# A change to a kernel

A Trainium2 kernel in raw Bass. Each change is traced through the code before it is run; then its result is given, and at the end why.

## The inputs

From the reference program:

~~~python
D_MODEL = 1024
BATCH = 1
SEQ = 256
DEPTH = 2
GRID_W = 64
CTX_LEN = 256
N_MOD = 9
D_FF = 2816
RMS_EPS = 1e-6
NEG_INF = -1e30
ROPE_THETA = 10000.0
N_MIX_GROUPS = 4
GROUP_W = D_MODEL // N_MIX_GROUPS
MIX_W = N_MIX_GROUPS * GROUP_W
MLA_HEADS = 4
MLA_NOPE = 64
MLA_ROPE = 32
MLA_V = GROUP_W // MLA_HEADS
MLA_Q_LORA = 256
MLA_KV_LORA = 128
MLA_QBLK = 128
NAT_HEADS = 4
NAT_HD = GROUP_W // NAT_HEADS
NAT_KR = 8
NAT_KC = 16
GDN_HEADS = 4
GDN_DK = 64
GDN_DV = GROUP_W // GDN_HEADS
GDN_CHUNK = 64
SSM_HEADS = 4
SSM_P = GROUP_W // SSM_HEADS
SSM_GROUPS = 2
SSM_STATE = 128
SSM_CHUNK = 128
CONV_K = 5
MLA_COLS = MLA_Q_LORA + MLA_KV_LORA + MLA_ROPE
NAT_COLS = 3 * GROUP_W
GDN_QK = GDN_HEADS * GDN_DK
GDN_QKV = 2 * GDN_QK + GDN_HEADS * GDN_DV
GDN_COLS = GDN_QKV + GROUP_W + 4 * GDN_HEADS
SSM_XBC = GROUP_W + 2 * SSM_GROUPS * SSM_STATE
SSM_COLS = GROUP_W + SSM_XBC + 2 * SSM_HEADS
IN_COLS = MLA_COLS + NAT_COLS + GDN_COLS + SSM_COLS
~~~

The reference program's inputs, by name, type and shape:

~~~text
x: float32 [1, 256, 1024]
c: float32 [1, 1024]
ctx: float32 [1, 256, 1024]
c_ctx: float32 [1024]
w_mod: float32 [2, 1024, 9216]
b_mod: float32 [2, 9216]
norm_g: float32 [2, 6, 1024]
ffn1_w1: float32 [2, 1024, 2816]
ffn1_w3: float32 [2, 1024, 2816]
ffn1_w2: float32 [2, 2816, 1024]
ffn2_w1: float32 [2, 1024, 2816]
ffn2_w3: float32 [2, 1024, 2816]
ffn2_w2: float32 [2, 2816, 1024]
w_in: float32 [2, 1024, 3256]
w_out: float32 [2, 1024, 1024]
mla_gq: float32 [2, 256]
mla_gkv: float32 [2, 128]
mla_wuq: float32 [2, 256, 384]
mla_wukv: float32 [2, 128, 512]
mla_gout: float32 [2, 256]
nat_rpb: float32 [2, 4, 15, 31]
nat_gout: float32 [2, 256]
gdn_conv_w: float32 [2, 5, 768]
gdn_a_log: float32 [2, 2, 4]
gdn_dt_bias: float32 [2, 2, 4]
gdn_gnorm: float32 [2, 64]
ssm_conv_w: float32 [2, 5, 768]
ssm_conv_b: float32 [2, 768]
ssm_a_log: float32 [2, 2, 4]
ssm_dt_bias: float32 [2, 2, 4]
ssm_d: float32 [2, 4]
ssm_gnorm: float32 [2, 256]
~~~

## The kernel

This version passes the check below. Parts that the changes do not touch are left out, as marked.

~~~python
from contextlib import ExitStack
import numpy as np
import concourse.bass as bass
from concourse import mybir
F32 = mybir.dt.float32
F32R = mybir.dt.float32r
ALU = mybir.AluOpType
ACT = mybir.ActivationFunctionType
AX = mybir.AxisListType.X
P = 128
RING = 4
SLOT = 8 * 272
# ... lines 13 to 15 left out
C_IDENT, C_ONES, C_TRI, C_NEG, C_HALF, C_NATM = 0, 128, 256, 512, 768, 896
# ... lines 17 to 23 left out
def constants(grid_w, window, theta, rope, lat):
    c = np.zeros((P, C_END), np.float32)
    j, i = np.arange(P)[:, None], np.arange(P)[None, :]
    c[:, C_IDENT:C_IDENT + P] = j == i
    c[:, C_ONES:C_ONES + P] = 1.0
    for d, keep in enumerate((j <= i, j >= i)):
        c[:, C_TRI + d * P:C_TRI + (d + 1) * P] = keep
        c[:, C_NEG + d * P:C_NEG + (d + 1) * P] = np.where(keep, 0.0, NEG)
# ... lines 32 to 53 left out
            c[64 + b, C_ROT + a] = -1.0
            c[64 + a, C_ROT + b] = 1.0
    c[:, C_DIR] = np.arange(P) % 32 < 16
    c[:, C_DIR + 1] = np.arange(P) % 32 >= 16
    for d in range(2):
        for level, s in enumerate(LEVELS):
            size = 1 << s
            same = (j // (2 * size)) == (i // (2 * size))
            lo, hi = (j // size) % 2 == 0, (i // size) % 2 == 1
            m = same & (lo & hi if d == 0 else ~lo & ~hi)
            at = C_LEV + (d * len(LEVELS) + level) * P
            c[:, at:at + P] = m
    return c
def trunk(nc, out, consts, x, c, ctx, c_ctx, w_mod, b_mod, norm_g, ffn1_w1, ffn1_w3, ffn1_w2,
          ffn2_w1, ffn2_w3, ffn2_w2, w_in, w_out, mla_gq, mla_gkv, mla_wuq, mla_wukv, mla_gout, nat_rpb,
          nat_gout, gdn_conv_w, gdn_a_log, gdn_dt_bias, gdn_gnorm, ssm_conv_w, ssm_conv_b, ssm_a_log,
          ssm_dt_bias, ssm_d, ssm_gnorm):
    LAYERS, D, _ = w_in.shape
    KC = D // P
    FF = ffn1_w1.shape[2]
    FB = FF // P
    LAT, CTX = x.shape[1], ctx.shape[1]
    T = LAT + CTX
    HALF = CTX
    assert LAT == CTX == 256 and D == 1024 and FF == 2816
    NMOD = w_mod.shape[2] // D
    NH = 4
    ROWS, RW = 4, 64
    NT = T // P
    MLA_SCALE, NAT_SCALE, GDN_SCALE = 96 ** -0.5, 64 ** -0.5, 64 ** -0.5
    PARTS = 2
    HB = FB // PARTS
    MOD_PIECES = NMOD * D // 256
    IN_PIECES = [[(1184, 256)], [(1440, 256)], [(1696, 256)], [(1952, 272)], [(2224, 256), (3248, 8)],
                 [(2480, 256)], [(2736, 256)], [(2992, 256)], [(0, 256)], [(256, 160)], [(416, 256)],
                 [(672, 256)], [(928, 256)]]
    IN_WIDTH = [sum(w for _, w in ranges) for ranges in IN_PIECES]
    OUT_PIECES = D // 256
    FFN_PIECES = [(f"{way}{part}", count) for part in range(PARTS) for way, count in (("up", HB), ("down", KC))]
    MOD_PLAN = {("start", 0): 8, ("ffn0", 0): 9, ("ffn1", 0): 3, ("gap0", 0): 3, ("mix", 0): 27, ("gap1", 0): 3,
                ("gap2", 0): 3, ("gap0", 1): 3, ("mix", 1): 13}
    assert sum(MOD_PLAN.values()) == LAYERS * MOD_PIECES
    stages = [(("start", 0), MOD_PLAN["start", 0], False)]
    MOD_AFTER = {("up0", 0, 0): ("ffn0", 0), ("up1", 0, 0): ("ffn1", 0)}
    GAP_BEFORE = {("in", 0): ("gap0", 0), ("up0", 0, 1): ("gap1", 0), ("up0", 1, 0): ("gap2", 0),
                  ("in", 1): ("gap0", 1)}
    for l in range(LAYERS):
        stages += [((name, l, 0), count, True) for name, count in FFN_PIECES]
        stages += [(("in", l), len(IN_PIECES), True), (("mix", l), MOD_PLAN["mix", l], False),
                   (("out", l), OUT_PIECES, True)]
        stages += [((name, l, 1), count, True) for name, count in FFN_PIECES]
    PIECES, SPLIT, SPLIT_PIECE = {}, [], []
    def next_piece(name, is_split):
        PIECES.setdefault(name, []).append(len(SPLIT))
        SPLIT.append(len(SPLIT_PIECE) if is_split else None)
        if is_split:
            SPLIT_PIECE.append(len(SPLIT) - 1)
    for name, count, is_split in stages:
        for j in range(count):
            next_piece(name, is_split)
            if name in MOD_AFTER and 1 <= j <= MOD_PLAN[MOD_AFTER[name]]:
                next_piece(MOD_AFTER[name], False)
            if name in GAP_BEFORE and j == 0:
                for _ in range(MOD_PLAN[GAP_BEFORE[name]]):
                    next_piece(GAP_BEFORE[name], False)
    MOD_FIRST, MOD_PIECE = {}, []
    for place, count in MOD_PLAN.items():
        MOD_FIRST[place] = len(MOD_PIECE)
        MOD_PIECE += PIECES[place]
    FIRST_PIECES = [PIECES[name][0] for name in PIECES if name[0] in ("up0", "in")]
    def ffn_mod(l, f, part, j):
        place = MOD_AFTER.get((f"up{part}", l, f))
        if place is None or not 1 <= j <= MOD_PLAN[place]:
            return None
        return MOD_FIRST[place] + j - 1
    es = ExitStack()
    with es:
        ARENA = 30336
        def sb(name, shape):
            return es.enter_context(nc.sbuf_tensor(name, shape, F32))
# ... lines 134 to 140 stand in the diff
        gpar = sb("gpar", [P, LAYERS, 36])
        modT = sb("modT", [P, LAYERS, NMOD * KC, 2])
        gpre = sb("gpre", [P, 3, KC, 2])
        gpost = sb("gpost", [P, 3, KC, 2])
        scT = sb("scT", [P, 2 * KC + 32])
        mod_row = sb("mod_row", [P, 256])
        epsc = sb("epsc", [P, 2])
        std = sb("std", [P, 64])
        rst = sb("rst", [P, 64])
        gates = sb("gates", [P, 12, NT, 16])
        small = sb("small", [P, 64])
        mlaw = sb("mlaw", [P, 2 * 384 + 512])
        ps = [es.enter_context(nc.psum_tensor(f"bank{b}", [P, 512], F32)) for b in range(8)]
        sems = {}
        def sem(name):
            if name not in sems:
                sems[name] = es.enter_context(nc.semaphore(name))
            return sems[name]
        ident = cst[:, C_IDENT:C_IDENT + P]
        ones = cst[:, C_ONES:C_ONES + P]
# ... lines 161 to 168 stand in the diff
            if len(shape) == 1:
                return v
            names = "abcd"[:len(shape)]
            return v.rearrange(f"p ({' '.join(names)}) -> p {' '.join(names)}",
                               **{k: s for k, s in zip(names, shape)})
        def rounded(name, at, *shape):
            return nc.alloc_sbuf_tensor_at(name, [P, *shape], F32R, offset=arena_at + 4 * at)
        uh, ul = rounded("uh", 0, KC, T), rounded("ul", 4096, KC, T)
        wh, wl = rounded("wh", 8192, 2, 2048), rounded("wl", 12288, 2, 2048)
        hh, hl = rounded("hh", 16384, HB, T), rounded("hl", 22016, HB, T)
        uTh, ul_in = rounded("uTh", ARENA, KC, T), rounded("ul_in", 15488, KC, T)
        wh_in, wl_in = rounded("wh_in", 19584, 2, SLOT), rounded("wl_in", 23936, 2, SLOT)
        sq = view(16384, KC, T)
        silu_t = view(27648, 2, T)
        sq_in, u_in = view(8192, KC, T), view(0, KC, T)
        ul_spare = view(7680, T)
        root, inverse = view(28160, P), view(28288, P)
        yacc = view(28672, T)
        convT = view(0, 12, T)
        zgG = view(6144, NT, 272)
        zgS = view(7232, NT, 264)
        nqkT = view(8288, 4, T)
        natv = view(10336, NT, 256)
        cT = view(11360, 3, T)
        krT = view(12896, T)
        qksq = view(28288, 4, T)
        qk_root = view(28288, T)
        csq = view(28800, 3, T)
        croot = view(28288, 2, P)
        CIN = 4
        cin = view(13408, CIN, 2, 260)
        mqT = view(13408, NH, T)
        mkT = view(15456, NH, T)
        mlav = view(17504, NT, 256)
        natb = uT[:, 0:4, :].rearrange("p (i b) (h n) -> p i (b h) n", i=2, h=2)
        att_o = uT[:, 4:8, :].rearrange("p (m b) (t n) -> p m (b t) n", m=2, t=2)
        rope_t = uT[:, 4:6, :].rearrange("p b (h n) -> p (b h) n", h=2)
        dec = view(18528, 2, 2, NH * P)
        prob = view(18528, 2, T)
        probT = view(19552, 2, T)
        AT = view(20576, 2, NT, NH * P)
        LT = view(24672, 2, NT, NH * P)
        lane_a = mlaw[:, 0:1024].rearrange("p (a b) -> p a b", a=32)
        lane_b = view(28768, 32, 32)
        lane_c = view(12384, 32, 32)
        lane_p = mlaw[:, 1024:1280]
        att_sq = view(29792, 256)
        UT = view(13408, 2, NT, NH * P)
        Tms = view(11360, 2, NH * P), view(18528, 2, NH * P)
        P1 = view(8288, 2, NH * P)
        XT = view(9312, 2, NH * P)
        k_tm = view(10336, NT, 256)
        b_tm = view(17504, NT, 256)
        v_tm = convT[:, 4:6, :].rearrange("p b (t n) -> p t b n", t=NT)
        x_tm = convT[:, 6:8, :].rearrange("p b (t n) -> p t b n", t=NT)
        o_tm = view(8288, NT, 256)
        y_tm = view(9312, NT, 256)
        sdec = view(19552, 2, NH * P)
        S_g = view(24672, 4, P)
        r_g = view(25184, 2, 256)
        vn_g = view(25696, 2, 256)
        kd_g = view(26208, 2, 256)
        tmp_g = view(26720, 2, 256)
        S_s = view(27232, 2, 256)
        tmp_s = view(27744, 2, 256)
        sc_s = uT[:, 4:6, :]
        xdt = uT[:, 6, :].rearrange("p (d n) -> p d n", d=2)
        xdc = uT[:, 7, :].rearrange("p (d n) -> p d n", d=2)
        fin_sq = view(20576, 2, NT, 256)
        xin = view(0, NT, D)
        prow = view(4096, LAYERS, 2, P)
        crow = view(4608, P)
        uTf = uT[:, :, :].rearrange("p k t -> p (k t)")
        HEAD_DMAS, PARAM_DMAS = 4, 1 + NT + LAYERS * 17
        START_EARLY = 8
        def rows(w):
            return w.rearrange("(k p) n -> p k n", p=P)
        weights_landed = [sem(f"weights_landed{s}") for s in range(RING)]
        met = sem("met")
        def meeting(eng):
# ... lines 249 to 377 left out
        def _(sp):
# ... lines 379 to 422 left out
            sp.dma_start(cst[:, 0:C_LEV], consts[:, 0:C_LEV]).then_inc(head_in, 16)
            sp.dma_start(cst[:, C_FLIP:C_END], consts[:, C_FLIP:C_END]).then_inc(head_in, 16)
# ... lines 425 to 453 left out
            sp.dma_start(cst[:, C_LEV:C_FLIP], consts[:, C_LEV:C_FLIP]).then_inc(params_in, 16)
# ... lines 455 to 495 left out
        def _(pe):
# ... lines 497 to 499 left out
            def setup():
                pe.wait_ge(params_in, 16 * PARAM_DMAS)
                pe.wait_ge(mod_copied, START_EARLY)
                for l in range(LAYERS):
                    for r, (at, n) in enumerate(((0, 120), (120, 76))):
                        last = pe.transpose(ps[0][:, l * 196 + at:l * 196 + at + n], prow[0:n, l, r, :],
                                            ident[0:n, 0:n])
                last.then_inc(setup_t, 1)
                for m in range(KC):
                    if m == 6:
                        pe.wait_ge(setup_copied, 1)
                    for t in range(NT):
                        last = pe.transpose(ps[(2 + m) % 8][:, t * P:(t + 1) * P],
                                            xin[:, t, m * P:(m + 1) * P], ident)
                    last.then_inc(setup_t, 1)
            def mod_turn(g, bank):
                pe.wait_ge(row_copied, g + 1)
                for b in range(2):
                    turned = pe.matmul(bank[:, 256 + 2 * b:258 + 2 * b], mod_row[:, b * P:(b + 1) * P],
                                       cst[:, C_SEL:C_SEL + 2], start=True, stop=True)
# ... lines 520 to 539 left out
            def spread(n, bank, hs):
                pe.wait_ge(inverse_ready, n + 1)
                at = quadrants(hs)
                for i in tiles_of(hs):
                    last = pe.matmul(bank[:, i * P:(i + 1) * P],
                                     cst[at, C_TILE + i:C_TILE + i + 1].to_broadcast([P - at.start, P]),
# ... lines 546 to 673 left out
            def qk_sums(l):
                pe.wait_ge(sem("qk_squared"), 4 * (l + 1))
                for b in range(4):
                    t0 = first_out(l) if b < 2 else 0
                    last = pe.matmul(ps[4][32 * b:32 * b + 32, t0:T], cst[:, C_PAIR:C_PAIR + 32], qksq[:, b, t0:T],
                                     start=True, stop=True)
                last.then_inc(sem("qk_sums"), 1)
            def qk_spread(l, b):
# ... lines 682 to 686 left out
                pe.matmul(ps[QK_BANKS[b]][:, t0:T], cst[at, C_SPREAD + (b % 2) * P:C_SPREAD + (b % 2 + 1) * P],
                          qk_root[at, t0:T], start=True, stop=True).then_inc(sem("qk_spread"), 1)
            def vx_turn(l, i):
# ... lines 690 to 692 left out
                for t in range(NT):
                    last = pe.transpose(ps[VX_BANKS[i]][:, t * P:(t + 1) * P], convT[:, 4 + i, t * P:(t + 1) * P], ident)
# ... lines 695 to 718 left out
            def c_spread(l):
                pe.wait_ge(sem("c_inverse"), l + 1)
                pe.wait_ge(sem("vx_copied"), 4 * (l + 1))
                for m in range(2):
                    for i in tiles_of(halves(l, m == 0)):
                        at = quadrants(halves(l, m == 0))
                        last = pe.matmul(ps[CSPREAD_BANKS[m]][:, i * P:(i + 1) * P],
                                         cst[at, C_TILE + i:C_TILE + i + 1].to_broadcast([P - at.start, P]),
# ... lines 727 to 756 left out
            def mla_rotate(l):
                rot = cst[64:96, C_ROT:C_ROT + 32]
# ... lines 759 to 797 left out
            def attention(l):
# ... lines 799 to 801 left out
                def scores(u):
                    mx, t, h = units[u]
                    if u >= 2:
                        pe.wait_ge(sem("att_exp"), u0 + u - 1)
                    n = keys(t) * P
                    bank = ps[u % 2]
                    if mx == 0:
                        q, k = mqT[0:96, h, t * P:(t + 1) * P], mkT[0:96, h, 0:n]
                    else:
                        at = slice(64 * (h % 2), 64 * (h % 2) + 64)
                        q, k = nqkT[at, h // 2, t * P:(t + 1) * P], nqkT[at, 2 + h // 2, 0:n]
                    biased = mx == 1 and t >= 2
                    if biased:
                        pe.wait_ge(sem("bias_masked"), l + 1)
                    last = pe.matmul(bank[:, 0:n], q, k, start=True, stop=not biased, skip_group_check=True)
                    if biased:
                        last = pe.matmul(bank[:, CTX:T], flip, natb[:, t - 2, h, :], start=False, stop=True,
                                         skip_group_check=True)
                    last.then_inc(sem("att_scores"), 1)
                def turn(u):
                    _, t, _ = units[u]
                    pe.wait_ge(sem("att_exp"), u0 + u + 1)
                    if u >= 2:
                        pe.wait_ge(sem("att_turned_copied"), u0 + u - 1)
                    for b in range(keys(t)):
                        last = pe.transpose(ps[2 + u % 2][:, b * P:(b + 1) * P],
                                            prob[:, u % 2, b * P:(b + 1) * P], ident)
                    last.then_inc(sem("att_turned"), 1)
                def weigh(u):
                    mx, t, h = units[u]
                    v = (mlav, natv)[mx]
                    pe.wait_ge(sem("att_turned_copied"), u0 + u + 1)
                    if u >= 2:
                        pe.wait_ge(sem("att_out"), u0 + u - 1)
                    for b in range(keys(t)):
                        last = pe.matmul(ps[4 + u % 2][:, 0:64], probT[:, u % 2, b * P:(b + 1) * P],
                                         v[:, b, h * 64:(h + 1) * 64], start=b == 0, stop=b == keys(t) - 1)
                    last.then_inc(sem("att_weighed"), 1)
                for u in range(len(units) + 2):
                    if u < len(units):
                        scores(u)
                    if 1 <= u <= len(units):
                        turn(u - 1)
                    if u >= 2:
                        weigh(u - 2)
                    if u and att_mod(l, u - 1) is not None:
                        mod_turn(att_mod(l, u - 1), ps[6])
                    if att_mod(l, u) is not None:
                        mod_product(att_mod(l, u), ps[6], att_mod(l, u))
            def att_turn(l, b):
                pe.wait_ge(sem("att_normed"), l + 1)
                if b >= 2:
                    pe.wait_ge(sem("att_turned_out"), 4 * l + b - 1)
                for t in tiles_of(halves(l, True)):
                    last = pe.transpose(ps[b % 2][:, t * P:(t + 1) * P],
                                        att_o[:, b // 2, t, (b % 2) * P:(b % 2 + 1) * P], ident)
                last.then_inc(sem("att_feature_major"), 1)
            def kb_turn(l, i):
                if i >= 2:
                    pe.wait_ge(sem("kb_copied"), 4 * l + i - 1)
                for t in range(NT):
                    last = pe.transpose(ps[i % 2][:, t * P:(t + 1) * P],
                                        convT[:, (8, 9, 2, 3)[i], t * P:(t + 1) * P], ident)
                last.then_inc(sem("kb_turned"), 1)
            def level_work(l, slot):
                if slot < 2:
                    for i in (2 * slot, 2 * slot + 1):
                        kb_turn(l, i)
                elif slot < 4:
                    if slot == 2:
                        pe.wait_ge(sem("kb_copied"), 4 * (l + 1))
                    for b in (2 * slot - 4, 2 * slot - 3):
                        att_turn(l, b)
            def level_mod_step(l, half):
                last, bank = level_mod(l, half - 1)
                if last is not None:
                    mod_turn(last, bank)
                if half == 8:
                    pe.wait_ge(sem("att_turned_out"), 4 * (l + 1))
                g, bank = level_mod(l, half)
# ... lines 882 to 889 stand in the diff
                    last = pe.matmul(bank[:, h * P:(h + 1) * P],
                                     gates[:, 5, t, c0:c0 + 1].to_broadcast([P, P]), tri(d),
                                     start=False, stop=h == NH - 1, skip_group_check=True)
                return last
            def levels(l):
                for t in range(NT):
                    w0 = (l * NT + t) * 2
                    for s in range(NLV):
                        c0 = w0 * NLV + 2 * s
                        for d in range(2):
                            if s == 0:
                                pe.wait_ge(sem("tu_set"), l * NT + t + 1)
                            else:
                                pe.wait_ge(sem("tu_done"), c0 - 2 + d + 1)
                            pe.wait_ge(sem("xt_ready"), c0 + d + 1)
                            for h in range(NH):
                                hs = slice(h * P, (h + 1) * P)
                                last = pe.matmul(ps[2 + d][:, hs], XT[:, d, hs], Tms[t % 2][:, d, hs],
                                                 start=True, stop=True)
                            last.then_inc(sem("p1_ready"), 1)
                        level_work(l, NLV * t + s)
                        level_mod_step(l, 2 * (NLV * t + s))
                        for d in range(2):
                            pe.wait_ge(sem("p1_copied"), c0 + d + 1)
                            if t and s == 0:
                                pe.wait_ge(sem("tu_done"), c0 - 2 + d + 1)
                            for h in range(NH):
                                hs = slice(h * P, (h + 1) * P)
                                if s < NLV - 1:
                                    pe.matmul(ps[4 + d][:, hs], UT[:, d, t, hs], P1[:, d, hs],
                                              start=True, stop=True)
                                last = pe.matmul(ps[6 + d][:, hs], P1[:, d, hs], UT[:, d, t, hs],
                                                 start=True, stop=True)
                            last.then_inc(sem("tu_ready"), 1)
                        level_mod_step(l, 2 * (NLV * t + s) + 1)
                level_mod_step(l, 2 * NLV * NT)
            def scan(l):
                for n in range(NT):
                    k = l * NT + n
                    ts = [tile_of(d, n) for d in range(2)]
                    if n:
                        pe.wait_ge(sem("sg_ready"), k)
                        for bank, blk in ((ps[0], 2), (ps[1], 0))[:1 if state_only(l, n) else 2]:
                            for d in range(2):
                                for i in range(2):
                                    last = pe.matmul(bank[:, (2 * d + i) * P:(2 * d + i + 1) * P],
                                                     convT[:, blk + i, ts[d] * P:(ts[d] + 1) * P],
                                                     S_g[:, 2 * d + i, :], start=True, stop=True)
                        last.then_inc(sem("ks_ready"), 1)
                    outputs = not state_only(l, n)
                    if n:
                        pe.wait_ge(sem("ss_ready"), k)
                    if outputs:
                        for d in range(2):
                            tk = slice(ts[d] * P, (ts[d] + 1) * P)
                            for g in range(2):
                                last = pe.matmul(ps[5][:, (2 * d + g) * P:(2 * d + g + 1) * P],
                                                 convT[:, 8 + g, tk], convT[:, 10 + g, tk], start=True, stop=True)
                        last.then_inc(sem("bc_ready"), 1)
                        for d in range(2):
                            decays(ps[6 + d], ts[d], d, 1).then_inc(sem("sgr_ready"), 1)
                    mods = mix_mods(l)[2][n]
                    mod_work(*mods, banks=(4,))
                    pe.wait_ge(sem("r_ready"), k + 1)
                    for d in range(2):
                        for h in range(NH):
                            last = pe.matmul(ps[2][:, d * 256 + h * 64:d * 256 + h * 64 + 64],
                                             UT[:, d, ts[d], h * P:(h + 1) * P],
                                             r_g[:, d, h * 64:(h + 1) * 64], start=True, stop=True)
                    last.then_inc(sem("vn_solved"), 1)
                    if outputs:
                        pe.wait_ge(sem("sc_ready"), outputs_before(l, n) + 1)
                    if n < NT - 1:
                        pe.wait_ge(sem("xd_ready"), (NT - 1) * l + n + 1)
                    else:
                        pe.wait_ge(sem("xdt_ready"), 4 * (k + 1))
                    for d in range(2 if outputs else 0):
                        for h in range(NH):
                            last = pe.matmul(ps[6][:, d * 256 + h * 64:d * 256 + h * 64 + 64],
                                             sc_s[:, d, h * P:(h + 1) * P], xdt[:, d, h * 64:(h + 1) * 64],
# ... lines 970 to 989 left out
                                                 AT[:, d, ts[d], h * P:(h + 1) * P], vn_g[:, d, hs],
                                                 start=True, stop=True)
                            at = 64 * (h % 2)
                            if n < NT - 1:
                                last = pe.matmul(ps[4][at:at + 64, (2 * d + h // 2) * 64:(2 * d + h // 2 + 1) * 64],
                                                 kd_g[:, d, hs], vn_g[:, d, hs], start=True, stop=True)
                    last.then_inc(sem("og_ready"), 1)
            def scan_out(l):
                pe.wait_ge(sem("ss_ready"), NT * (l + 1))
                pe.wait_ge(sem("sg_ready"), NT * (l + 1))
                pe.wait_ge(sem("scan_normed"), l + 1)
                for b, src in enumerate((o_tm, o_tm, y_tm, y_tm)):
                    for t in tiles_of(halves(l, True)):
                        last = pe.transpose(ps[b][:, t * P:(t + 1) * P],
                                            src[:, t, (b % 2) * P:(b % 2 + 1) * P], ident)
                    last.then_inc(sem("scan_feature_major"), 1)
            def out_proj(l, hs):
                t0 = HALF * hs[0]
                for m in range(KC):
                    j, b = divmod(m, 2)
                    split = SPLIT[PIECES["out", l][j]]
                    if b == 0:
                        pe.wait_ge(wl_ready, split + 1)
                    pe.wait_ge(y_copied, y_before(l, 1) + m - 1 + Y_CREDIT)
                    for k in range(KC):
                        if m == 0:
                            wait_low(pe, l, "out", k)
                        ws = slice(k * 256 + b * P, k * 256 + (b + 1) * P)
                        w_parts = wh[:, split % 2, ws], wl[:, split % 2, ws]
                        last = split_product(ps[Y_BANKS[b]][:, t0:T], w_parts, (uh[:, k, t0:T], ul[:, k, t0:T]),
                                             k == 0, k == KC - 1)
                    last.then_inc(y_mixed, 1)
                    if b == 1:
                        pe.drain().then_inc(pieces_done, 1)
            def store():
                for m in range(KC):
                    wait_x(pe, 3 * LAYERS - 1, m)
                for t in range(2):
                    for i in range(2):
                        for m in range(4):
                            last = pe.transpose(ps[2 * t + i][:, m * P:(m + 1) * P],
                                                xT[:, 4 * i + m, CTX + t * P:CTX + (t + 1) * P], ident)
                        last.then_inc(sem("out_turned"), 1)
            pe.wait_ge(head_in, 16 * HEAD_DMAS)
            pe.transpose(ps[1][:, 0:16], crow[0:16, :], ident[0:16, 0:16]).then_inc(cond_turned, 1)
            pe.wait_ge(cond_ready, 1)
            mod_work(0, START_EARLY, banks=(6, 0))
            setup()
            meet()
            mod_work(START_EARLY, MOD_PLAN["start", 0], banks=(6, 0))
            prenorm(0, 0)
            pe.wait_ge(mod_copied, MOD_PLAN["start", 0])
            for l in range(LAYERS):
                ffn(l, 0, pre_halves(l, 0))
                gap(l, 0)
                proj(l)
                meet()
                chunks(l)
                attention(l)
                levels(l)
                meet()
                scan(l)
                scan_out(l)
                meet()
                out_proj(l, post_halves(l, 1))
                gap(l, 1)
                ffn(l, 1, pre_halves(l, 2))
                gap(l, 2)
            store()
        @block.scalar
        def _(act):
            meet = meeting(act)
            link = linked(act, sem("act_link"))
            A = nc.scalar.activation
            def setup():
                act.wait_ge(params_in, 16 * PARAM_DMAS)
                act.wait_ge(sem("const_set"), 1)
                act.wait_ge(setup_t, 1)
                A(prm[:, :, :].rearrange("p l n -> p (l n)"), ps[0][:, 0:LAYERS * 196], ACT.Copy
                  ).then_inc(setup_copied, 1)
# ... lines 1070 to 1075 stand in the diff
                act.wait_ge(mods_done, g + 1)
                if g:
                    act.wait_ge(row_turned, g)
                A(mod_row[:, :], bank[:, 256:512], ACT.Copy).then_inc(row_copied, 1)
            def mod_column_out(g, bank):
                l, p = divmod(g, MOD_PIECES)
                act.wait_ge(row_turned, g + 1)
                A(modT[:, l, 2 * p:2 * p + 2, :], bank[:, 256:260].rearrange("p (b v) -> p b v", b=2),
                  ACT.Copy).then_inc(mod_copied, 1)
            def mod_work(first, last, banks=(6,)):
                def bank(g):
                    return ps[banks[(g - first) % len(banks)]]
                for g in range(first, last):
                    if g > first and len(banks) == 2:
                        mod_column_out(g - 1, bank(g - 1))
                    mod_row_out(g, bank(g))
                    if g == last - 1 or len(banks) == 1:
                        mod_column_out(g, bank(g))
            def round_piece(n, floats, high=wh):
                act.wait_ge(weights_landed[n % RING], 32 * (n // RING + 1))
                if SPLIT[n] >= 2:
                    act.wait_ge(pieces_done, SPLIT[n] - 1)
                A(high[:, SPLIT[n] % 2, 0:floats], ring[:, n % RING, 0:floats], ACT.Copy).then_inc(wh_ready, 1)
            def norm(n, bank, hs):
                act.wait_ge(sums_ready, n + 1)
                at = quadrants(hs)
                A(root[at, :], bank[at, 0:P], ACT.Sqrt, bias=epsc[at, 0:1], scale=1.0 / D).then_inc(rms_ready, 1)
            def gain(l, j, m, hs):
                q = 3 * l + j
                if m == 0:
                    act.wait_ge(post_ready, q + 1)
                act.wait_ge(y_sq, KC * q + m + 1)
                for h in hs:
                    y = uT[:, m, h * HALF:(h + 1) * HALF]
                    last = A(y, y, ACT.Copy, scale=gpost[:, j, m, h:h + 1])
                last.then_inc(y_gained, 1)
            def load_sqrt():
                A(small[:, 60:61], epsc[:, 0:1], ACT.Sqrt)
            def round_next(l, j):
                l2, j2 = after(l, j)
                if l2 == LAYERS:
                    return
                if j2 == 1:
                    act.wait_ge(pieces_done, SPLIT[PIECES["down1", l, 0][-1]] + 1)
                    round_piece(PIECES["in", l2][0], KC * IN_WIDTH[0], wh_in)
                else:
                    round_piece(PIECES["up0", l2, j2 // 2][0], 2048)
            def prenorm(l, j, second=(None, None), third=(None, None)):
                hs = pre_halves(l, j)
                t0 = HALF * hs[0]
                p = 3 * l + j
                u, high = (u_in, uTh) if j == 1 else (uT, uh)
                for m in range(KC):
                    if p:
                        wait_x(act, p - 1, m)
                    A(squares_of(j)[:, m, t0:T], xT[:, m, t0:T], ACT.Square).then_inc(x_squared, 1)
                    if m == 4 and second[0] is not None:
                        mod_row_out(*second)
                    if m == KC - 1 and second[0] is not None:
                        mod_column_out(*second)
                norm(6 * l + 2 * j, ps[PRE_BANK], hs)
                if third[0] is not None:
                    mod_row_out(*third)
                act.wait_ge(mod_ready, p + 1)
                for m in range(KC):
                    if 0 in hs:
                        act.wait_ge(x_scaled, 8 * p + m + 1)
                        A(u[:, m, 0:CTX], u[:, m, 0:CTX], ACT.Identity, scale=gpre[:, j, m, 0:1],
                          bias=modT[:, l, 3 * j * KC + m, 0:1]).then_inc(u_act, 1)
                    act.wait_ge(u_dve, 8 * p + m + 1)
                    if 0 in hs:
                        act.wait_ge(u_act, 8 * p + m + 1)
                    A(high[:, m, t0:T], u[:, m, t0:T], ACT.Copy).then_inc(uh_ready, 1)
                    if m == 1 and third[0] is not None:
                        mod_column_out(*third)
            def gap(l, j):
                first, second, third = gap_mods(l, j)
                hs = post_halves(l, j)
                if first[0] is not None:
                    mod_row_out(*first)
# ... lines 1156 to 1162 left out
            def ffn(l, f, hs):
                t0 = HALF * hs[0]
                i = 2 * l + f
                for part in range(PARTS):
                    up, down = PIECES[f"up{part}", l, f], PIECES[f"down{part}", l, f]
                    g0 = FB * i + HB * part
                    for j in range(HB):
# ... lines 1170 to 1177 left out
                        A(hh[:, j, t0:T], silu_t[:, j % 2, t0:T], ACT.Copy).then_inc(hh_ready, 1)
# ... lines 1179 to 1193 left out
            def proj(l):
# ... lines 1195 to 1206 left out
                for n, (kind, j, c0, w, (to, b)) in enumerate(UNITS):
# ... lines 1208 to 1227 left out
                    A(dst, src, ACT.Copy, scale=scale).then_inc(proj_copied, 1)
# ... lines 1229 to 1256 left out
            def vx_out(l, i):
                act.wait_ge(sem("vx_turned"), 4 * l + i + 1)
                A(convT[:, 4 + i, :], ps[VX_BANKS[i]][:, :], ACT.Copy).then_inc(sem("vx_copied"), 1)
# ... lines 1260 to 1282 left out
            def mla_q(l, h):
                t0 = first_out(l)
                act.wait_ge(sem("mla_q"), NH * l + h + 1)
                A(mqT[0:96, h, t0:T], ps[MLA_BANKS[h % 2]][0:96, t0:T], ACT.Copy, scale=MLA_SCALE
                  ).then_inc(sem("mla_q_copied"), 1)
            def mla_v(l, i):
                act.wait_ge(sem("mla_v"), 2 * l + i + 1)
                A(mlav[:, 2 * i:2 * i + 2, :], ps[MLA_BANKS[i]][:, :].rearrange("p (t n) -> p t n", t=2), ACT.Copy
                  ).then_inc(sem("mla_v_copied"), 1)
            def chunks(l):
# ... lines 1293 to 1304 left out
                for t in range(NT):
                    act.wait_ge(sem("lt_ready"), (l * NT + t) * 2 + 2)
                    for q in range(4):
                        o = slice(32 * q, 32 * q + 32)
                        at = lane_a[o, :, :].rearrange("p i (d t h) -> p d t h i", d=2, t=NT)
                        last = A(at[:, :, t], LT[o, :, t, :].rearrange("p d (h n) -> p d h n", h=NH)[:, :, :, o],
                                 ACT.Copy)
                    last.then_inc(sem("diag_copied"), 1)
            def attention(l):
# ... lines 1314 to 1325 left out
                def copy(u):
# ... lines 1327 to 1330 left out
                    A(probT[:, u % 2, 0:n], ps[2 + u % 2][:, 0:n], ACT.Copy).then_inc(sem("att_turned_copied"), 1)
# ... lines 1332 to 1354 left out
            def level_work(l, slot):
                if slot < 2:
                    for i in (2 * slot, 2 * slot + 1):
                        act.wait_ge(sem("kb_turned"), 4 * l + i + 1)
                        A((b_tm, b_tm, k_tm, k_tm)[i][:, :, (i % 2) * P:(i % 2 + 1) * P],
                          ps[i % 2][:, :].rearrange("p (t n) -> p t n", t=NT), ACT.Copy).then_inc(sem("kb_copied"), 1)
                elif slot < 4:
                    t0 = HALF * halves(l, True)[0]
                    for b in (2 * slot - 4, 2 * slot - 3):
                        act.wait_ge(sem("att_feature_major"), 4 * l + b + 1)
                        A(uT[:, b, t0:T], ps[b % 2][:, t0:T], ACT.Copy, scale=prm[:, l, 189 + b:190 + b]
# ... lines 1366 to 1379 left out
            def levels(l):
                def spread(dst, src, t):
                    for q in range(4):
                        o = slice(32 * q, 32 * q + 32)
                        at = src[o, :, :].rearrange("p x (d t h) -> p d t h x", d=2, t=NT)
                        last = A(dst.rearrange("p d (h n) -> p d h n", h=NH)[o, :, :, o], at[:, :, t], ACT.Copy)
# ... lines 1386 to 1394 left out
                for t in range(NT):
                    w0 = (l * NT + t) * 2
                    for s in range(NLV):
                        c0 = w0 * NLV + 2 * s
                        for d in range(2):
                            act.wait_ge(sem("p1_ready"), c0 + d + 1)
                            A(P1[:, d, :], ps[2 + d][:, :], ACT.Copy).then_inc(sem("p1_copied"), 1)
# ... lines 1402 to 1407 left out
            def scan(l):
# ... lines 1409 to 1422 left out
                for b in range(4):
                    act.wait_ge(sem("scan_feature_major"), 4 * l + b + 1)
                    at = (195, 195, 193, 194)[b]
                    A(uT[:, 4 + b, t0:T], ps[b][:, t0:T], ACT.Copy, scale=prm[:, l, at:at + 1])
            def out_proj(l, hs):
                t0 = HALF * hs[0]
                for j in range(OUT_PIECES):
                    round_piece(PIECES["out", l][j], 2048)
                    if j == 0:
                        for m in range(KC):
                            A(uh[:, m, t0:T], uT[:, m, t0:T], ACT.Copy).then_inc(uh_ready, 1)
# ... lines 1434 to 1439 left out
            def store():
                for i in range(4):
                    act.wait_ge(sem("out_turned"), i + 1)
                    A(view(i * 512, 512), ps[i][:, :], ACT.Copy).then_inc(sem("out_copied"), 1)
# ... lines 1444 to 1470 left out
        def _(dve):
# ... lines 1472 to 1475 left out
            def wide(a, n):
                return a.unsqueeze(len(a.shape)).to_broadcast([*a.shape, n])
# ... lines 1478 to 1646 left out
            def gate_raw(l):
                dve.wait_ge(proj_copied, NU * l + IN_LAST_UNIT[4] + 1)
                for w, raw in enumerate((zgG[:, :, 264:272], zgS[:, :, 256:264])):
                    for d in range(2):
                        bias = gpar[:, l, d * 8 + w * 4:d * 8 + w * 4 + 4].unsqueeze(1).to_broadcast([P, NT, 4])
# ... lines 1652 to 1655 left out
            def gate_steps(l):
# ... lines 1657 to 1668 left out
                TT(G[5], G[6], gpar[:, l, 16:32].unsqueeze(1).to_broadcast([P, NT, 16]), ALU.mult
# ... lines 1670 to 1709 left out
            cos, sin, rt = cst[lo, C_COS:C_COS + LAT], cst[lo, C_SIN:C_SIN + LAT], rope_t[lo]
            def rope_q(l):
                for i in range(2):
                    dve.wait_ge(sem("q_turned"), 2 * l + i + 1)
                    TT(rt[:, 2 * i:2 * i + 2, :], ps[MLA_BANKS[i]][lo, :].rearrange("p (h n) -> p h n", h=2),
                       sin.unsqueeze(1).to_broadcast([32, 2, LAT]), ALU.mult).then_inc(sem("q_rotated"), 1)
                q = mqT[lo, :, CTX:T]
                link(TT(q, q, cos.unsqueeze(1).to_broadcast([32, NH, LAT]), ALU.mult))
                link(TT(q, q, rt, ALU.add))
            def rope_k(l):
# ... lines 1720 to 1725 left out
                link(V.tensor_copy(mkT[lo, :, :], krT[lo, :].unsqueeze(1).to_broadcast([32, NH, T])))
            def mask_bias(l):
                dve.wait_ge(nat_bias_in, 256 * (l + 1))
                nb = uT[:, 0:4, :].rearrange("p b n -> p (b n)").rearrange("p (r n) -> p r n", n=RW)
                mask = cst[:, C_NATM:C_NATM + RW].unsqueeze(1).to_broadcast([P, 2 * NH * ROWS, RW])
# ... lines 1731 to 1755 left out
            def lane_first(j):
# ... lines 1757 to 1759 left out
                TT(lane_product(j), wide(lane_a[:, w:32, j], w), lane_c[:, j:j + 1, 0:w].to_broadcast([P, n, w]),
# ... lines 1761 to 1768 left out
            def lanes_end(l):
                dve.wait_ge(sem("lane_updated"), lane_count[0])
                link(TS(flat[1], flat[2], cst[:, C_DIR:C_DIR + 1], None, ALU.mult))
                link(STT(lane_b[:, :, :], lane_c[:, ::-1, ::-1], cst[:, C_DIR + 1:C_DIR + 2], lane_b[:, :, :],
# ... lines 1773 to 1832 left out
            def scan(l):
# ... lines 1834 to 1842 left out
                for n in range(NT):
# ... lines 1844 to 1862 left out
                    for d in range(2 if outputs else 0):
                        dve.wait_ge(sem("sdec_ready"), 2 * f + d + 1)
                        bc = ps[5][:, d * 256:(d + 1) * 256].rearrange("p (g n) -> p g n", g=2)
                        last = TT(sc_s[:, d, :].rearrange("p (g r n) -> p g r n", g=2, r=2),
                                  sdec[:, d, :].rearrange("p (g r n) -> p g r n", g=2, r=2),
                                  bc.unsqueeze(2).to_broadcast([P, 2, 2, P]), ALU.mult)
# ... lines 1869 to 1915 left out
                for b in range(2):
                    last = TT(sq_y[:, :, b * P:(b + 1) * P].rearrange("p t (h n) -> p t h n", h=2),
                              x_tm[:, t0:NT, b].rearrange("p t (h n) -> p t h n", h=2),
                              wide(gpar[:, l, 32 + 2 * b:34 + 2 * b], 64).unsqueeze(1).to_broadcast([P, nt, 2, 64]),
# ... lines 1920 to 1989 left out
        def _(pool):
            meet = meeting(pool)
            G = nc.gpsimd
            def wide(a, n):
                return a.unsqueeze(len(a.shape)).to_broadcast([*a.shape, n])
# ... lines 1995 to 2020 left out
            for l in range(LAYERS):
# ... lines 2022 to 2039 left out
                for t in range(NT):
# ... lines 2041 to 2044 left out
                    for s in range(NLV):
                        c0 = w0 * NLV + 2 * s
                        for d in range(2):
# ... lines 2048 to 2050 left out
                            G.tensor_tensor(heads(XT[:, d, :]), heads(LT[:, d, t, :]),
                                            cst[:, at:at + P].unsqueeze(1).to_broadcast([P, NH, P]), ALU.mult
# ... lines 2053 to 2107 left out
~~~

## The check

Each version is built for the chip and then run in the instruction-level simulator with its race detector on. The run must end, and the outputs must be finite and agree with the reference within bounds. A version can fail by a data race, a semaphore race, a deadlock, NaN or inf, wrong values, a read of memory that it has not written, or a refusal by the build. The simulator fills memory that was never written with NaN and refuses most reads of bytes that still belong to an earlier tile.

## Change 1, to the kernel above

~~~diff
--- before.py
+++ after.py
@@ -134,7 +134,10 @@
         arena_at = -(-nc.sbuf_base // 32) * 32
         arena = sb("arena", [P, ARENA])
         uT = sb("uT", [P, KC, T])
+        cst_at = -(-nc.sbuf_base // 32) * 32
         cst = sb("cst", [P, C_END])
+        ident_r = nc.alloc_sbuf_tensor_at("ident_r", [P, P], F32R, offset=cst_at + 4 * C_IDENT)
+        negmask_r = nc.alloc_sbuf_tensor_at("negmask_r", [P, 2, P], F32R, offset=cst_at + 4 * C_NEG)
         xT = sb("xT", [P, KC, T])
         ring = sb("ring", [P, RING, SLOT])
         prm = sb("prm", [P, LAYERS, 196])
@@ -161,8 +164,6 @@
         flip = cst[:, C_FLIP:C_FLIP + P]
         def tri(d):
             return cst[:, C_TRI + d * P:C_TRI + (d + 1) * P]
-        def negmask(d):
-            return cst[:, C_NEG + d * P:C_NEG + (d + 1) * P]
         def view(at, *shape, parts=slice(0, P)):
             n = int(np.prod(shape))
             v = arena[parts, at:at + n]
@@ -882,8 +883,8 @@
                 if g is not None:
                     mod_product(g, bank, max(g - 1, mix_mods(l)[1][0]))
             def decays(bank, t, d, kind):
-                last = pe.matmul(bank[:, :].rearrange("p (h n) -> p h n", h=NH), ident,
-                                 negmask(d).unsqueeze(1).to_broadcast([P, NH, P]), start=True, stop=False,
+                last = pe.matmul(bank[:, :].rearrange("p (h n) -> p h n", h=NH), ident_r[:, :],
+                                 negmask_r[:, d, :].unsqueeze(1).to_broadcast([P, NH, P]), start=True, stop=False,
                                  skip_group_check=True)
                 for h in range(NH):
                     c0 = d * 8 + kind * 4 + h
@@ -1070,6 +1071,8 @@
                 for m in range(KC):
                     act.wait_ge(setup_t, 2 + m)
                     A(xT[:, m, :], ps[(2 + m) % 8][:, :], ACT.Copy).then_inc(setup_copied, 1)
+                A(ident_r[:, :], ident, ACT.Copy)
+                A(negmask_r[:, :, :], cst[:, C_NEG:C_NEG + 2 * P].rearrange("p (d n) -> p d n", d=2), ACT.Copy)
                 for l in range(LAYERS):
                     link(A(gpar[:, l, 16:32], gpar[:, l, 16:32], ACT.Exp))
             def mod_row_out(g, bank):
~~~

### Trace

1. Hunks in order.
 - Allocation: `cst_at` is taken before `cst`. `ident_r` [P, 128] sits at byte `cst_at + 0`, and `negmask_r` [P, 2, 128] at `cst_at + 2048`; both are F32R.
 - Helper `negmask(d)` is removed.
 - `decays`: the first matmul now takes `ident_r` and `negmask_r` and writes a whole 512-column bank.
 - ScalarE `setup`: two Copies are added after the eight `xT` copies. No semaphore is added or removed.

2. Do the aliases cover the intended bytes? `arena_at` uses the same round-up form before its `sb` call, and `rounded` names are laid on it. `uT` takes 8*512*4 = 16384 bytes, a multiple of 32, so a start aligned before it stays aligned after it. `ident_r` covers floats 0 to 127. `negmask_r` starts at float 512 and covers 256 floats, ending at 768 = `C_HALF`. Direction d is at 512 + 128d, as in the removed helper. No neighbour constant is touched. The names add no bytes, since they lie inside `cst`. Whether an allocation at a fixed offset moves `nc.sbuf_base` before `xT` is allocated is not shown; in the printed code the other such allocations come after the `sb` calls.

3. Are the source bytes present when ScalarE reads them? The writer is `sp.dma_start(cst[:, 0:C_LEV], ...)` with `head_in`. ScalarE does not print a wait on `head_in`. PE runs `pe.wait_ge(head_in, 16 * HEAD_DMAS)` before all of its setup transposes, and ScalarE waits `setup_t`. The chain DMA, PE, `setup_t`, ScalarE orders the read. The later DMA to `cst[:, C_LEV:C_FLIP]` writes other columns.

4. Does PE still read `ident` while ScalarE rewrites it? PE `setup` increments `setup_t` once for the parameter transposes and once per m. At m = 0 ScalarE waits for 2, at m = 3 for 5, at m = 7 for 9. The total is 1 + 8 = 9, so the last wait covers every setup transpose. The `crow` transpose and the early `mod_work` stand before them on PE, and matmuls complete in program order. After `setup()` PE goes directly to `meet()`, with no use of `ident` between. The next printed users (`vx_turn`, `turn`, `kb_turn`) are past that meeting. The body of `meeting` and ScalarE's main order are left out, so whether the meeting covers completed work is not printed. No printed VectorE or GpSimd line reads columns 0:128 or 512:768 in setup.

5. Can the in-place Copies harm each other or the next instruction? Each has identical source and destination addresses in the same element order. Their ranges are disjoint, and the following `gpar` Exp touches another tensor. No two of the three share bytes, so no link is needed there. The preceding `xT` copies are also unrelated. The input and output are 4-byte SBUF elements, legal for ScalarE, whose compute is fp32.

6. Is every F32R byte written under that name before `decays`? Copy one writes all of `ident_r`; Copy two writes both d planes of `negmask_r`, shape [P, 2, 128] on both sides. `decays` first matters in the chunk work, after ffn, gap, proj and another `meet()`. ScalarE is strict FIFO and has incremented many semaphores that PE depends on by then, such as `uh_ready`. The operands therefore come from rounding writes rather than from the raw DMA.

7. Is the matmul legal? Stationary is [128, 128] F32R and moving is [128, 4, 128] F32R with a zero step on the h dimension and a unit inner step: 512 columns, one bank, output fp32. Both operands have one dtype. `split_product` already feeds F32R operands of 512 columns from `wh` and `uh`.

8. Does mixing with fp32 continuations break accumulation? The first matmul has `start=True` over all 512 columns, clearing and setting the bits; the following ones use `start=False`. PSUM accumulation is fp32, and by the Trainium skill's PSUM page a matmul without the first flag adds wherever the bit is set. The group's flags are unchanged.

9. Do values move? Identity entries 0 and 1 are exact. Kept mask entries are 0.0 and stay exact. Masked entries carry `NEG`, whose value is left out; rounding shifts it relatively by a small amount, and it serves only to push an exponent down. Later fp32 transposes read 0 and 1 unchanged. `negmask` has no remaining printed caller.

10. No printed line yields a fault. The riskiest access is the rewrite of `ident` under PE transposes, closed by `act.wait_ge(setup_t, 2 + m)` at m = 7 and the following `meet()`. What is left is the unseen meeting body and the allocator's treatment of the early fixed-offset names. The forecast is a pass.

Verdict before the run: it passes the check (chance of passing: 84 in 100).

### Result

The version read memory that it had not written, or went out of bounds.

~~~text
RuntimeError: Attempt to read data for sbuf tensor cst (id: 8) accessed memory that's potentially conflicting with
  - ident_r_49 (line 139, 
~~~

## Trying a fix

The message, cut after `line 139, `, refuses a read through `cst` of bytes that conflict with `ident_r`. `A(ident_r[:, :], ident, ACT.Copy)` rewrites columns 0:128 under the F32R name, but `ident` still reads them through `cst` in `vx_turn`, `turn`, `kb_turn` and `store`. Equal values do not make the names interchangeable. The reading instruction is not shown. The first `ident_r` allocation sets it off. The rounded identity needs bytes of its own. Ring slot 3 has a spare tail: only input pieces 3 and 4 exceed 2048 floats, and their numbers are 64, 65, 193 and 194, slots 0, 1, 1 and 2. Its last 128 floats fit exactly, without growing SBUF. `negmask_r` can stay, since its fp32 helper has no printed caller.

~~~diff
--- before.py
+++ after.py
@@ -135,10 +135,9 @@
         arena = sb("arena", [P, ARENA])
         uT = sb("uT", [P, KC, T])
+        ring_at = -(-nc.sbuf_base // 32) * 32
+        ring = sb("ring", [P, RING, SLOT])
         cst_at = -(-nc.sbuf_base // 32) * 32
         cst = sb("cst", [P, C_END])
-        ident_r = nc.alloc_sbuf_tensor_at("ident_r", [P, P], F32R, offset=cst_at + 4 * C_IDENT)
-        negmask_r = nc.alloc_sbuf_tensor_at("negmask_r", [P, 2, P], F32R, offset=cst_at + 4 * C_NEG)
         xT = sb("xT", [P, KC, T])
-        ring = sb("ring", [P, RING, SLOT])
         prm = sb("prm", [P, LAYERS, 196])
         gpar = sb("gpar", [P, LAYERS, 36])
@@ -154,4 +153,6 @@
         small = sb("small", [P, 64])
         mlaw = sb("mlaw", [P, 2 * 384 + 512])
+        ident_r = nc.alloc_sbuf_tensor_at("ident_r", [P, P], F32R, offset=ring_at + 4 * (RING * SLOT - P))
+        negmask_r = nc.alloc_sbuf_tensor_at("negmask_r", [P, 2, P], F32R, offset=cst_at + 4 * C_NEG)
         ps = [es.enter_context(nc.psum_tensor(f"bank{b}", [P, 512], F32)) for b in range(8)]
         sems = {}
~~~

Columns 0:128 of `cst` now keep one name, so the fp32 transposes stay legal. `ident_r` fills floats 8576 to 8703 of `ring`, beyond the 2048 floats used in slot 3, and `ring` now starts aligned behind `uT`. The space total is unchanged. Remaining risks are a left-out access to that tail, a left-out fp32 read of the mask, the mask's in-place Copy across two names, and an ordering fault in the F32R reads. The piece count makes a pass likely. Chance of passing: 77 in 100.

The patched version passed the check.

The run confirms that the identity's own bytes end the conflict, and that `negmask_r` may stay over `cst`; the patched version was not run on a chip. The patch ends the refusal by removing the identity's overlap. The try blames the `ident_r` allocation, but an allocation over `cst` is not refused by itself: the mask's overlap stays and passes. It gives up the last 128 floats of ring slot 3. "only input pieces 3 and 4 exceed 2048 floats" guesses at left-out mod and down transfers. Renumbered pieces could overwrite `ident_r`. The ring's move was not tested alone.

## Why change 1 failed

The deciding rule is read from the check's statement and the message, and the patched version's pass agrees with it: most reads are refused when their bytes were last written under another tensor's name. Before the change no printed line laid a second name over the identity's columns, so every read under the old name agreed with their owner.

On a chip the copy would put the same 0 and 1 back in place, and both names mean the same address, so only the checker objects (not run).

The trace in hindsight. Step 9 went wrong: "Later fp32 transposes read 0 and 1 unchanged." It compared values and did not ask under which name the bytes were read. Step 4 had even listed `vx_turn`, `turn` and `kb_turn` as later users of `ident`, but tested them only for time order. Step 6 tested ownership in one direction, that the F32R bytes are written under their new names, and never in the other. Step 9's remark that `negmask` has no printed caller left was the right test, and the patched version's pass agrees with it; the same test on `ident` fails. Step 10's "No printed line yields a fault" is false for the same reason: it ranked the rewrite as a timing risk and closed it with a wait, which cannot settle ownership. Step 4's nine `setup_t` increments and step 2's range for the mask, from float 512 up to 768, hold.

To carry over. When a change lays a second tensor name over existing bytes and writes through it, list every later read under the old name, even if the values stay identical. Most such reads are refused unless the bytes have been written again under the old name before them. Here the simulator accepted the overlay only where no such read was printed.
